# A change to a kernel

A Trainium2 kernel in raw Bass. Each change is traced through the code before it is run; then its result is given, and at the end why.

## The inputs

From the reference program:

~~~python
D_MODEL = 1024
BATCH = 1
SEQ = 256
DEPTH = 2
N_A_LAYERS = DEPTH // 2
N_B_LAYERS = DEPTH - N_A_LAYERS
RET_HEADS = 4
RET_QK_DIM = D_MODEL // RET_HEADS
RET_V_DIM = 2 * RET_QK_DIM
RET_CHUNK = 128
RET_ROT_BASE = 10000.0
ATT_HEADS = 8
ATT_HEAD_DIM = D_MODEL // ATT_HEADS
ROPE_DIM = ATT_HEAD_DIM // 4
ROPE_THETA = 500000.0
MOBA_BLOCK = 256
MOBA_TOPK = 3
MOBA_Q_CHUNK = 32
N_GROUPS = 4
EXPERTS_PER_GROUP = 4
D_EXPERT = D_MODEL // 2
EXPERT_TOPK = 2
NORM_EPS = 1e-6
DEPTH_2 = 4
N_MIXERS = 3
MEM_LEN = 256
EPS = 1e-6
DA_HEADS = 8
DA_QK_DIM = 64
DA_V_DIM = 2 * DA_QK_DIM
Q_BLOCK = 128
REL_BUCKETS = 32
REL_MAX_DIST = 128
HG_EXPAND = 128
HG_HEADS = D_MODEL // HG_EXPAND
HG_V_DIM = D_MODEL // HG_HEADS
HG_CHUNK = 64
SG_CHUNK = 128
SG_GROUPS = 8
SG_WIDTH = D_MODEL
SG_GROUP_DIM = SG_WIDTH // SG_GROUPS
CA_HEADS = 4
CA_HEAD_DIM = D_MODEL // CA_HEADS
D_FF = int(math.ceil(8 * D_MODEL / 3 / 256)) * 256
N_A = (DEPTH_2 + 2) // 3
N_B = (DEPTH_2 + 1) // 3
def setup_inputs(seed=0):
    out = dict(first_inputs(seed))
    for name, value in second_inputs(seed + 1).items():
        if name != "x":
            out[name + "_2"] = value
    return out
def setup_inputs(seed=0):
    import zlib
    import numpy as np
    out = dict(_drawn_inputs(seed))
    spreads = {}
    factors = {'attn_norm': 3.715,
     'router_expert_b': 7.304,
     'norm_cross_2': 8.0,
     'norm_mem_2': 8.0,
     'norm_final_2': 2.796,
     'da_lk1_2': 3.289,
     'da_lk2_2': 5.79,
     'da_subln_2': 3.051,
     'hg_lower_bounds_2': 4.706,
     'hg_onorm_2': 5.927,
     'sg_vnorm_2': 8.0}
    for name, (base, spread) in spreads.items():
        noise = np.random.default_rng([zlib.crc32(name.encode()), seed]).standard_normal(out[name].shape)
        drawn = base * np.exp(spread * noise) if base else spread * noise
        out[name] = __import__('jax').numpy.asarray(drawn.astype(out[name].dtype))
    for name, factor in factors.items():
        out[name] = (out[name] * factor).astype(out[name].dtype)
    return out
~~~

## The kernel

This version passes the check below. Parts that the changes do not touch are left out, as marked.

~~~python
from contextlib import ExitStack
import math
import concourse.bass as bass
import numpy as np
from concourse import mybir
F32 = mybir.dt.float32
F32R = mybir.dt.float32r
U32 = mybir.dt.uint32
ALU = mybir.AluOpType
ACT = mybir.ActivationFunctionType
AX = mybir.AxisListType
P = 128
S = 256
T = S // P
D = 1024
KC = D // P
EPS = 1e-6
WIDE = 512
PIECE = 1024
WP = KC * WIDE // PIECE
KP = KC // WP
FU = 256
DP = FU // P
D_FF = int(math.ceil(8 * D / 3 / 256)) * 256
FFN_UNITS = D_FF // FU
GROUPS, EXPERTS, D_EXPERT = 4, 4, D // 2
MOE_UNITS = GROUPS * EXPERTS * D_EXPERT // FU
PER_EXPERT = D_EXPERT // FU
ROUTER = GROUPS + GROUPS * EXPERTS
# ... lines 30 to 37 left out
SLOTS = P // 2
ALL = GROUPS * EXPERTS
# ... lines 40 to 49 stand in the diff
    first, each = {"cross": (4, (4, 4, 4, 0)), "diff": (4, (2, 2, 2, 2, 2, 2, 0, 0)),
                   "moba": (2, (1, 1, 1, 1, 1, 1, 0, 0))}[s.which]
    ends = [first + sum(each[:j + 1]) for j in range(len(each))]
# ... lines 53 to 62 left out
        self.wide, self.out, self.down, self.turn, self.norm, self.h, self.soft, self.heads, self.mixed = (
            count[k] for k in COUNTED)
        self.chunk, self.src, self.blocks, self.width, self.col = chunk, src, blocks, width, col
        self.halves, self.units, self.moe, self.last = halves, units, moe, last
        self.func, self.fused, self.hook, self.early = func, fused, hook, early
        self.n_heads, self.comps, self.chunks, self.dv = n_heads, comps, chunks, dv
        self.causal, self.scale, self.which, self.layer = causal, scale, which, layer
# ... lines 70 to 73 left out
    def add(kind, turns="", what=(), **counted):
        stages.append(Stage(kind, c, **dict(what)))
        for k, v in counted.items():
            c[k] += v
        for m in turns:
            c["turn"] += 1
            TURNS.append(m)
# ... lines 81 to 90 left out
    def gated(units, moe, last=False):
        n = units if moe is None else 0
        add("gated", what=dict(units=units, moe=moe, last=last), wide=n, out=n, down=n, h=1)
    def softmax(heads, comps, chunks, dv, causal, width, which, layer, v_blocks=2, chunk=0):
# ... lines 95 to 174 left out
TURNS = []
PLAN, TOTAL = plan()
# ... lines 177 to 182 stand in the diff
def moes_ahead(n):
    return sum(p.kind == "gated" and p.moe is not None and p.wide <= n for p in PLAN)
# ... lines 185 to 188 left out
def build(nc, dram, out):
    ctx = ExitStack()
    with ctx:
        def sb(name, words, dt=F32):
            return ctx.enter_context(nc.sbuf_tensor(name, [P, words], dt))
        def sem(name):
            return ctx.enter_context(nc.semaphore(name))
# ... lines 196 to 202 left out
        xh = sb("xh", 2 * KC * S, F32R)
        xl = sb("xl", 2 * KC * S, F32R)
        h = sb("h", T * D)
        proj = sb("proj", T * 6144)
        qk = sb("qk", 2 * KC * S)
        y = sb("y", T * D)
        tmp = sb("tmp", T * D)
        table = sb("table", 1536)
        gain = sb("gain", D)
        hidden_h, hidden_l = sb("hidden_h", T * FU, F32R), sb("hidden_l", T * FU, F32R)
        ident = sb("ident", P)
        stat = sb("stat", 192)
        comb = sb("comb", T * ALL)
        lam = sb("lam", 4)
        largest = sb("largest", 1, mybir.dt.int32)
# ... lines 218 to 222 left out
        yv = y[:, :].rearrange("p (t d) -> p t d", t=T)
# ... lines 224 to 226 left out
        bank = [ctx.enter_context(nc.psum_tensor(f"bank{b}", [P, 512], F32)) for b in range(8)]
        skew = nc.dram_tensor("skew", (8 * P * 385,), F32).ap()
        bias_dram = nc.dram_tensor("bias_dram", (8 * 384,), F32).ap()
        def at_of(b):
            at = (b // 2) * 4096 + (b % 2) * 512
# ... lines 232 to 241 left out
        def by_chunk(b):
            return b[:, :].rearrange("p (k m) -> p k m", k=4)
        def hidden_of(s, u):
            if isinstance(u, int) and u == s.units - 1:
                return xh[:, 0:T * FU], xl[:, 0:T * FU]
            return hidden_h[:, :], hidden_l[:, :]
        def moe_wide(u, i):
            if u == 0:
                return stage_w[:, :] if i else proj[:, 0:WP * PIECE]
            return pair_w[i][:, :]
        def moe_down(u, i):
# ... lines 253 to 270 stand in the diff
        landed_d = [sem(f"landed_d{p}") for p in range(DP)]
        split_hw, split_lw = sem("split_hw"), sem("split_lw")
# ... lines 273 to 275 left out
        taken = [sem("taken0"), sem("taken1")]
# ... lines 277 to 285 left out
        logits_done = sem("logits_done")
# ... lines 287 to 302 left out
            sem("hg_prod"), sem("hg_kept"), sem("hg_out"))
        sg_w_in, sg_squared, sg_w_ready, sg_mixed = (
# ... lines 305 to 322 stand in the diff
            return sum(p.kind == "gated" and p.moe is None for p in PLAN[:PLAN.index(s)]) + 1
        block = ctx.enter_context(nc.Block())
        @block.sync
        def _(sp):
            def load_wide(n, first=False, moes=0, behind=None):
                for p in range(WP):
                    if not first:
                        sp.wait_ge(split_lw, 4 * (n - 1) + p + 1)
                    if behind is not None:
                        sp.wait_ge(used_mw[1], WP * (STEPS * behind + STEPS - 2) + p + 1)
# ... lines 333 to 403 left out
        def _(pool):
            step, roots = [0], [0]
            def link(ins):
                step[0] += 1
                ins.then_inc(g_step, 1)
                pool.wait_ge(g_step, step[0])
# ... lines 410 to 432 left out
            def skew_bias():
# ... lines 434 to 436 left out
                rows = bias_dram.rearrange("(h a j) -> h a j", h=8, a=1).broadcast_to([8, P, 384])
# ... lines 438 to 476 left out
        def _(act):
            step = [0]
            def link(ins):
                step[0] += 1
                ins.then_inc(s_step, 1)
                act.wait_ge(s_step, step[0])
# ... lines 483 to 514 left out
            def linear(s):
                out_v = pv(s.width)
                func = {"": ACT.Copy, "silu": ACT.Silu, "sigmoid": ACT.Sigmoid, "gelu": ACT.Gelu}[s.func]
                def one(i):
# ... lines 519 to 563 left out
            def next_wide(s, p):
                act.wait_ge(used_mw[0], WP * (STEPS * s.moe + STEPS - 1) + p + 1)
                high_wide(s.wide, p)
# ... lines 567 to 588 stand in the diff
                    if v:
                        act.wait_ge(way.gated, v)
                    act.activation(qk[:, GATED0:GATED0 + FU], bank[4 + v % 2][:, 0:FU], ACT.Silu).then_inc(way.silu, 1)
                def hidden(v):
                    act.wait_ge(way.turned, v + 1)
                    if v:
# ... lines 595 to 611 stand in the diff
                keep_z(PAIRS - 1)
                for p in range(WP - 2, WP):
                    next_wide(s, p)
            def every(s):
                way = ways[s.moe]
                steps = STEPS * s.moe
                with act.Fori(0, PAIRS) as q:
                    for u in range(HALVES):
                        for i in range(2):
                            n = 2 * u + i
                            act.wait_ge(used_mw[i], WP * (steps + HALVES * q + u + 1))
                            for t in range(T):
                                act.activation(y[:, t * FU:(t + 1) * FU], bank[4 + t][:, 0:FU], ACT.Silu)\
                                    .then_inc(way.silu, 1)
                            act.wait_ge(way.turned, 2 * HALVES * q + n + 1)
                            act.activation(qk[:, 0:T * FU], bank[6][:, :], ACT.Copy).then_inc(way.kept, 1)
                for p in range(WP):
                    next_wide(s, p)
# ... lines 630 to 675 left out
            def attention(s):
# ... lines 677 to 719 left out
                H = s.n_heads
# ... lines 721 to 735 left out
            def keep_half(s, half):
                a = PLAN[PLAN.index(s) - 1]
                for t in range(T):
                    act.wait_ge(turned, 4 * s.turn + 2 * half + t + 1)
                    scale = table[:, GAIN0 + a.layer:GAIN0 + a.layer + 1] if a.which == "diff" else 1.0
# ... lines 741 to 766 left out
            for s in PLAN:
# ... lines 768 to 770 left out
                if s.kind == "turn":
# ... lines 772 to 779 left out
                    if s.turn == 0:
                        act.wait_ge(lam_exp, 1)
                        act.activation(lam[:, 0:4], lam[:, 0:4], ACT.Exp).then_inc(lam_exp, 1)
                elif s.kind == "prenorm" and s.src == "mem":
                    act.wait_ge(lb_exp, 1)
                    act.activation(stat[:, 128:160], stat[:, 128:160], ACT.Exp).then_inc(lb_exp, 1)
# ... lines 786 to 789 left out
                elif s.kind == "gated":
                    if s.moe is not None:
                        for t in range(T):
                            act.wait_ge(logits_turned, 2 * s.moe + t + 1)
# ... lines 794 to 801 stand in the diff
                        with act.Else():
                            every(s)
# ... lines 804 to 811 left out
                elif s.kind == "values":
                    for t in range(T):
                        act.wait_ge(taken[t], s.out)
# ... lines 815 to 822 left out
        def _(dve):
            step, roots = [0], [0]
            vec = nc.vector
            def link(ins):
                step[0] += 1
                ins.then_inc(v_step, 1)
                dve.wait_ge(v_step, step[0])
            def signal(what, at=190):
                vec.memset(stat[:, at:at + 1], 0.0).then_inc(what, 1)
# ... lines 832 to 865 left out
            def scale(s, t):
# ... lines 867 to 908 left out
            def linear(s):
                out_v = pv(s.width)
                def one(i):
# ... lines 912 to 935 left out
            def residual(s):
                nxt = after(s)
                def add(t, half, i):
                    if t == 0:
                        dve.wait_ge(rows0_done, s.wide + i + 1)
                    else:
                        dve.wait_ge(used_w, WP * (s.wide + i + 1))
                    hs = hv[:, t, half * WIDE:(half + 1) * WIDE]
                    vec.tensor_tensor(hs, hs, bank[4 + t][:, :], ALU.add).then_inc(taken[t], 1)
# ... lines 945 to 976 left out
                dve.wait_ge(taken[1], s.out + 2)
# ... lines 978 to 981 left out
                scale(nxt, 1)
                if dense and after(nxt).early:
                    low_wide(s.wide + 1 + i, WP - 1)
            def keep_early(s):
# ... lines 986 to 1094 stand in the diff
                        dve.wait_ge(way.scattered, 4 * q + i + 1)
                        if q:
                            dve.wait_ge(way.added, 4 * (q - 1) + i + 1)
                        hs = hv[:, t, half * WIDE:(half + 1) * WIDE]
                        vec.tensor_tensor(hs, hs, scatter_bank(i)[:, :], ALU.add).then_inc(way.added, 1)
                def gate(v):
                    dve.wait_ge(way.silu, v + 1)
                    if v:
                        dve.wait_ge(way.turned, v)
# ... lines 1104 to 1127 stand in the diff
                next_wide(s, WP - 2)
# ... lines 1129 to 1137 stand in the diff
                            n = 2 * u + i
                            for t in range(T):
                                dve.wait_ge(way.silu, 4 * HALVES * q + 2 * n + t + 1)
                                vec.scalar_tensor_tensor(
                                    out=y[:, 512 + t * FU:512 + (t + 1) * FU], in0=y[:, t * FU:(t + 1) * FU],
                                    scalar=comb[:, bass.ds(2 * q + (t * ALL + i), 1)], in1=bank[4 + t][:, FU:2 * FU],
                                    op0=ALU.mult, op1=ALU.mult).then_inc(way.gated, 1)
                            dve.wait_ge(used_md[i], DP * (steps + HALVES * q + u + 1))
                            for t in range(T):
                                for half in range(2):
                                    hs = hv[:, t, half * WIDE:(half + 1) * WIDE]
                                    vec.tensor_tensor(hs, hs, bank[2 * t + half][:, :], ALU.add).then_inc(way.added, 1)
                for p in range(WP):
                    next_wide(s, p)
                dve.wait_ge(way.added, 4 * MOE_UNITS)
            def gated(s):
# ... lines 1154 to 1165 stand in the diff
                def gate(u, t):
                    dve.wait_ge(silu_done, 2 * (s.down + u) + t + 1)
                    up, sl = bank[4 + t][:, FU:2 * FU], y[:, t * FU:(t + 1) * FU]
                    o = y[:, 512 + t * FU:512 + (t + 1) * FU]
                    vec.tensor_tensor(o, sl, up, ALU.mult).then_inc(taken[t], 1)
# ... lines 1171 to 1262 left out
            def attention(s):
# ... lines 1264 to 1271 left out
                H, C = s.n_heads, s.comps
                def masked(i):
# ... lines 1274 to 1277 left out
                    lg, b = proj[:, SOFT0 + (i % 2) * 512:], bank[4 + i % 2]
                    m = proj[:, BIAS0 + j * S:BIAS0 + (j + 1) * S] if s.which == "diff" else table[:, CAUSAL0:CAUSAL0 + S]
                    for t in range(T):
                        best = stat[:, 16 + 2 * i + t:17 + 2 * i + t]
# ... lines 1282 to 1288 left out
                def combine(j):
# ... lines 1290 to 1295 left out
                    for t in range(T):
                        n = P * (t + 1)
                        e0, e1 = (tmp[:, ((j % 2) * 2 + c) * 512 + t * S:][:, 0:n] for c in range(2))
# ... lines 1299 to 1547 left out
        def _(pe):
# ... lines 1549 to 1678 left out
            def router(s):
# ... lines 1680 to 1690 left out
                for t in range(T):
                    pe.wait_ge(logits_kept, 2 * s.moe + t + 1)
                    mm = pe.transpose(bank[7][:, t * ROUTER:(t + 1) * ROUTER], tmp[0:ROUTER, 1024 + t * P:1024 + (t + 1) * P],
                                      ident[0:ROUTER, 0:ROUTER])
                mm.then_inc(used_router, 1)
                pe.wait_ge(grouped, s.moe + 1)
# ... lines 1697 to 1737 stand in the diff
                        for k in range(KP):
# ... lines 1739 to 1745 stand in the diff
                def turn_hidden(v):
# ... lines 1747 to 1752 stand in the diff
                    mm.then_inc(way.turned, 1)
                def down(v):
# ... lines 1755 to 1762 stand in the diff
                            for i in range(2):
                                half = slice(i * SLOTS, (i + 1) * SLOTS)
                                mm = pe.matmul(bank[side][half, :], qk[:, HIDDEN0 + p * P:][:, half],
                                               moe_down(u, i)[:, p * PIECE + side * WIDE:][:, 0:WIDE],
# ... lines 1767 to 1801 stand in the diff
                def unit(q, u, i):
                    n = 2 * u + i
                    for t in range(T):
                        x = slice(t * P, (t + 1) * P)
                        for p in range(WP):
                            pe.wait_ge(landed_mw[u][p], 32 * (q + (PAIRS * s.moe + 1)))
# ... lines 1808 to 2107 left out
    both = np.concatenate([gate.reshape(D, n, FU), up.reshape(D, n, FU)], axis=2)
# ... lines 2109 to 2113 left out
    wide, down = [], []
# ... lines 2115 to 2136 left out
    half = dim // 2
# ... lines 2138 to 2184 left out
    wide, down = _streams(a)
# ... lines 2186 to 2208 left out
~~~

## The check

Each version is built for the chip and then run in the instruction-level simulator with its race detector on. The run must end, and the outputs must be finite and agree with the reference within bounds. A version can fail by a data race, a semaphore race, a deadlock, NaN or inf, wrong values, a read of memory that it has not written, or a refusal by the build. The simulator fills memory that was never written with NaN and refuses most reads of bytes that still belong to an earlier tile.

## Change 1, to the kernel above

~~~diff
--- before.py
+++ after.py
@@ -40,10 +40,10 @@
 PAIRS = ALL // 2
 HALVES = MOE_UNITS // PAIRS // 2
 STEPS = HALVES * PAIRS
-PICK0, SLOT0, PICKW0, GATED0, HIDDEN0 = 0, 2048, 2816, 3328, 3840
-SEL0, RANK0 = 192, 224
+GATED0, HIDDEN0 = 2048, 2560
+SEL0, RANK0, SLOTW0 = 192, 224, 256
 HEADS0 = 144
-Z0, X0 = 6144, 7168
+X0 = 6144
 COUNTED = ("wide", "out", "down", "turn", "norm", "h", "soft", "heads", "mixed")
 PIECES = T * WP
 def v_pieces(s):
@@ -177,6 +177,14 @@
 def kept(m):
     n = sum(4 if k == "s" else 2 for k in TURNS[:m])
     return n
+def gather_at(v):
+    return {0: 1, 1: 2, 2: 3, 4: 4, 6: 5, 8: 6, 10: 7}.get(v)
+def turn_at(v):
+    return 0 if v == 1 else v // HALVES if v and v % HALVES == 0 else None
+def scatter_at(v):
+    return (v - 3) // HALVES if v % HALVES and v >= 3 else None
+def issued(at, v):
+    return sum(at(w) is not None for w in range(v))
 def moe_of(s):
     m = PLAN[PLAN.index(s) + 3]
     return m.moe if m.kind == "gated" else None
@@ -253,18 +261,31 @@
             if u == 0:
                 return stage_d[:, :] if i else proj[:, WP * PIECE:(WP + DP) * PIECE]
             return pair_d[i][:, :]
-        def moe_x(q):
-            return tmp[:, KC * P:2 * KC * P] if q % 2 else proj[:, X0:X0 + KC * P]
-        def picks(q, t):
-            return qk[:, PICK0 + t * ALL * SLOTS + q * P:][:, 0:P]
-        def weighted(q, t):
-            return qk[:, PICKW0 + (q % 2) * S + t * P:][:, 0:P]
+        def moe_x(r):
+            return qk[:, 0:KC * S] if r % 2 == 0 else proj[:, X0:X0 + KC * S]
+        def gathered_part(e, b):
+            if e < 2:
+                return moe_x(0).rearrange("p (k m) -> p k m", k=KC)[:, 4 * b:4 * b + 4, e * P:(e + 1) * P]
+            at = (4 * (e % 2) + 2 * b) * S
+            return moe_x(e // 2)[:, at:at + 2 * S]
+        def gathered_bank(e, b):
+            return by_chunk(bank[2 + b]) if e < 2 else bank[2 + b][:, :]
+        def picks(t, at, n):
+            return xh[:, t * ALL * SLOTS + at:][:, 0:n]
+        def y_high(t):
+            return xh[:, KC * S + t * D:KC * S + (t + 1) * D]
+        def y_low(t):
+            return xl[:, KC * S + t * D:KC * S + (t + 1) * D]
         def slots(q):
-            return qk[:, SLOT0 + (q % 3) * S:SLOT0 + (q % 3 + 1) * S]
+            return (hidden_l if q % 2 else hidden_h)[:, 0:S]
         def scatter_bank(i):
             return bank[(2, 3, 7, 2)[i]]
-        def z_half(half):
-            return proj[:, Z0 + half * WIDE:Z0 + (half + 1) * WIDE]
+        def z_high(half):
+            return xl[:, half * WIDE:(half + 1) * WIDE]
+        def z_low(half):
+            return xl[:, D + half * WIDE:D + (half + 1) * WIDE]
+        def slot_weight(q):
+            return tmp[:, SLOTW0 + q:SLOTW0 + q + 1]
         def columns(s, i):
             return slice(s.col, s.col + WIDE) if s.blocks == 1 else bass.ds(s.col + i * WIDE, WIDE)
         landed_w = [sem(f"landed_w{p}") for p in range(WP)]
@@ -305,18 +326,22 @@
             sem("sg_w_in"), sem("sg_squared"), sem("sg_w_ready"), sem("sg_mixed"))
         stored, out_stored = sem("stored"), sem("out_stored")
         table_free = sem("table_free")
-        grouped, ranked, counted = sem("grouped"), sem("ranked"), sem("counted")
+        grouped, totaled, ranked, counted = sem("grouped"), sem("totaled"), sem("ranked"), sem("counted")
         landed_mw = [[sem(f"landed_mw{u}{p}") for p in range(WP)] for u in range(HALVES)]
         landed_md = [[sem(f"landed_md{u}{p}") for p in range(DP)] for u in range(HALVES)]
         used_mw = [sem(f"used_mw{i}") for i in range(2)]
         used_md = [sem(f"used_md{i}") for i in range(2)]
         class Way:
             def __init__(self, n):
-                self.picked, self.gathered, self.slots_kept = sem(f"picked{n}"), sem(f"gathered{n}"), sem(f"slots_kept{n}")
+                self.picked, self.gathered = sem(f"picked{n}"), sem(f"gathered{n}")
+                self.y_high, self.y_split = sem(f"y_high{n}"), sem(f"y_split{n}")
+                self.slots_turned, self.slots_kept = sem(f"slots_turned{n}"), sem(f"slots_kept{n}")
+                self.weights, self.weighed, self.weights_kept = (
+                    sem(f"weights{n}"), sem(f"weighed{n}"), sem(f"weights_kept{n}"))
                 self.x_left, self.x_right = sem(f"x_left{n}"), sem(f"x_right{n}")
                 self.silu, self.gated, self.turned, self.kept = (
                     sem(f"moe_silu{n}"), sem(f"moe_gated{n}"), sem(f"moe_turned{n}"), sem(f"moe_kept{n}"))
-                self.z_left, self.z_right = sem(f"z_left{n}"), sem(f"z_right{n}")
+                self.z_high, self.z_low = sem(f"z_high{n}"), sem(f"z_low{n}")
                 self.scattered, self.added = sem(f"scattered{n}"), sem(f"added{n}")
         ways = [Way(n) for n in range(2)]
         def down0(s):
@@ -567,22 +592,27 @@
             def sparse(s):
                 way = ways[s.moe]
                 steps = STEPS * s.moe
-                def keep_gathered(q):
-                    act.wait_ge(way.gathered, 3 * q + 1)
+                def keep_gathered(e):
+                    act.wait_ge(way.gathered, 2 * e + 1)
+                    if e >= 4:
+                        for i in range(2):
+                            act.wait_ge(used_mw[i], WP * (steps + 4 * (e // 2 - 1)))
+                    act.activation(gathered_part(e, 0), gathered_bank(e, 0), ACT.Copy).then_inc(way.x_left, 1)
+                def keep_slots(q):
+                    act.wait_ge(way.slots_turned, q + 1)
                     if q >= 2:
-                        for i in range(2):
-                            act.wait_ge(used_mw[i], WP * (steps + HALVES * (q - 1)))
-                    act.activation(moe_x(q)[:, 0:WIDE], bank[2][:, :], ACT.Copy).then_inc(way.x_left, 1)
-                    act.wait_ge(way.gathered, 3 * q + 3)
-                    if q >= 3:
-                        act.wait_ge(way.scattered, 4 * (q - 2))
+                        act.wait_ge(way.scattered, 4 * (q - 1))
                     act.activation(slots(q), bank[7][:, 0:S], ACT.Copy).then_inc(way.slots_kept, 1)
                 def keep_z(q):
                     for i in range(2):
                         act.wait_ge(used_md[i], DP * (steps + HALVES * (q + 1)))
                     if q:
                         act.wait_ge(way.scattered, 4 * q)
-                    act.activation(z_half(0), bank[0][:, :], ACT.Copy).then_inc(way.z_left, 1)
+                    else:
+                        act.wait_ge(way.weights_kept, 1)
+                    for half in range(2):
+                        act.activation(z_high(half), bank[half][:, :], ACT.Copy, scale=slot_weight(q))\
+                            .then_inc(way.z_high, 1)
                 def silu(v):
                     for i in range(2):
                         act.wait_ge(used_mw[i], WP * (steps + v + 1))
@@ -595,17 +625,19 @@
                         for i in range(2):
                             act.wait_ge(used_md[i], DP * (steps + v))
                     act.activation(qk[:, HIDDEN0:HIDDEN0 + FU], bank[6][:, 0:FU], ACT.Copy).then_inc(way.kept, 1)
+                for t in range(T):
+                    act.activation(y_high(t), yv[:, t, :], ACT.Copy).then_inc(way.y_high, 1)
                 keep_gathered(0)
                 for v in range(STEPS):
-                    q = v // HALVES
                     if v:
                         hidden(v - 1)
                     silu(v)
-                    if v % HALVES == 0:
-                        if q:
-                            keep_z(q - 1)
-                        if q + 1 < PAIRS:
-                            keep_gathered(q + 1)
+                    if v and v % HALVES == 0:
+                        keep_z(v // HALVES - 1)
+                    if gather_at(v) is not None:
+                        keep_gathered(gather_at(v))
+                    if turn_at(v) is not None:
+                        keep_slots(turn_at(v))
                 hidden(STEPS - 1)
                 for p in range(WP - 2):
                     next_wide(s, p)
@@ -794,8 +826,7 @@
                             act.activation(tmp[0:ROUTER, 1024 + t * P:1024 + (t + 1) * P], bank[6 - t][0:ROUTER, t * P:(t + 1) * P],
                                            ACT.Copy).then_inc(logits_kept, 1)
                         act.wait_ge(logits_done, 2 * s.moe + 1)
-                        act.activation(stat[:, 0:8], stat[:, 0:8], ACT.Exp)
-                        act.activation(stat[:, 8:10], stat[:, 8:10], ACT.Exp).then_inc(logits_done, 1)
+                        act.activation(stat[:, 0:16], stat[:, 0:16], ACT.Exp).then_inc(logits_done, 1)
                         act.wait_ge(counted, s.moe + 1)
                         with act.If(act.value_load(largest[0:1, 0:1], min_val=0, max_val=S) < SLOTS + 1):
                             sparse(s)
@@ -986,109 +1017,122 @@
                 if after(s).early:
                     keep_split(after(s).turn, after(s).chunk, range(2))
             def route(s):
+                ROWS = 1 + GROUPS
                 lg = stat[:, 16:16 + T * ROUTER].rearrange("p (t n) -> p t n", t=T)
+                all_rows = stat[:, 16:16 + T * ROUTER].rearrange("p (r c) -> p r c", r=T * ROWS)
                 pg = stat[:, 0:8].rearrange("p (t g) -> p t g", t=T)
-                dv2 = stat[:, 8:10].rearrange("p (t g) -> p t g", t=T)
-                rank = stat[:, 168:176].rearrange("p (t g) -> p t g", t=T)
-                def rows(a, g):
-                    return tmp[:, a:a + T * g].rearrange("p (t g) -> p t g", t=T)
-                sel, weights = rows(SEL0, ALL), comb[:, :].rearrange("p (t n) -> p t n", t=T)
-                m, km, gate, v1, v2, w1, w2 = (rows(2 * i, 1) for i in range(7))
-                key, one_g, el, e1, e2, wi, rest = (rows(16 + 8 * i, 4) for i in range(7))
-                prod = rows(128, 16)
-                def wide(a, g):
-                    return a.broadcast_to([P, T, g])
+                dv = stat[:, 8:16].rearrange("p (t g) -> p t g", t=T)
+                rank = stat[:, 168:172].rearrange("p (r c) -> p r c", r=1).broadcast_to([P, T * ROWS, 4])
+                def rows(a):
+                    return tmp[:, a:a + T * ROUTER].rearrange("p (r c) -> p r c", r=T * ROWS)
+                def tops(a):
+                    return tmp[:, a:a + T * ROWS].rearrange("p (r c) -> p r c", c=1)
+                key, one1, one2 = (rows(T * ROUTER * n) for n in range(3))
+                rest, both = rows(T * ROUTER * 3), rows(T * ROUTER * 3)
+                top1, top2, km = (tops(160 + T * ROWS * n) for n in range(3))
+                def wide(a):
+                    return a.broadcast_to([P, T * ROWS, 4])
                 def best(values, top, one):
                     link(vec.tensor_reduce(top, values, AX.X, ALU.max))
-                    link(vec.tensor_tensor(key, values, wide(top, 4), ALU.is_equal))
+                    link(vec.tensor_tensor(key, values, wide(top), ALU.is_equal))
                     link(vec.tensor_tensor(key, key, rank, ALU.mult))
                     link(vec.tensor_reduce(km, key, AX.X, ALU.max))
-                    link(vec.tensor_tensor(one, key, wide(km, 4), ALU.is_equal))
-                for t in range(T):
-                    for g in range(4):
-                        ins = vec.memset(stat[:, 168 + 4 * t + g:169 + 4 * t + g], float(4 - g))
+                    link(vec.tensor_tensor(one, key, wide(km), ALU.is_equal))
+                def by_group(a, t):
+                    return a.rearrange("p (t r) c -> p t r c", t=T)[:, t, 1:ROWS, :]
+                def group_of(t):
+                    return one1[:, t * ROWS, :]
+                for c in range(4):
+                    ins = vec.memset(stat[:, 168 + c:169 + c], float(4 - c))
                 link(ins)
                 dve.wait_ge(late_in, 64)
                 dve.wait_ge(used_router, s.moe + 1)
                 bias = stat[:, 128 + ROUTER * s.moe:128 + ROUTER * (s.moe + 1)].rearrange("p (t n) -> p t n", t=1)
                 link(vec.tensor_tensor(lg, bank[7][:, 0:T * ROUTER].rearrange("p (t n) -> p t n", t=T),
                                        bias.broadcast_to([P, T, ROUTER]), ALU.add))
-                def spread(out, e):
+                best(all_rows, top1, one1)
+                link(vec.scalar_tensor_tensor(out=rest, in0=one1, scalar=-3e38, in1=all_rows, op0=ALU.mult, op1=ALU.add))
+                best(rest, top2, one2)
+                link(vec.tensor_tensor(both, one1, one2, ALU.add))
+                def chosen(out, a):
                     for t in range(T):
                         ins = vec.tensor_tensor(
-                            out[:, t, :].rearrange("p (g e) -> p g e", g=GROUPS),
-                            one_g[:, t, :].rearrange("p (g e) -> p g e", e=1).broadcast_to([P, GROUPS, EXPERTS]),
-                            e[:, t:t + 1, :].broadcast_to([P, GROUPS, EXPERTS]), ALU.mult)
+                            out[:, t * ALL:(t + 1) * ALL].rearrange("p (g e) -> p g e", g=GROUPS),
+                            group_of(t).rearrange("p (g e) -> p g e", e=1).broadcast_to([P, GROUPS, EXPERTS]),
+                            by_group(a, t), ALU.mult)
                     return ins
-                best(lg[:, :, 0:4], m, one_g)
-                link(vec.tensor_tensor(pg, lg[:, :, 0:4], wide(m, 4), ALU.subtract))
-                ev = lg[:, :, 4:ROUTER].rearrange("p t (g e) -> p t e g", g=GROUPS)
-                pr = prod.rearrange("p t (e g) -> p t e g", e=EXPERTS)
-                for t in range(T):
-                    ins = vec.tensor_tensor(pr[:, t], ev[:, t], one_g[:, t:t + 1, :].broadcast_to([P, EXPERTS, GROUPS]),
-                                            ALU.mult)
-                link(ins)
-                link(vec.tensor_reduce(el, pr, AX.X, ALU.add))
-                best(el, v1, e1)
-                link(vec.tensor_scalar(rest, e1, 3e38, None, ALU.mult))
-                link(vec.tensor_tensor(rest, el, rest, ALU.subtract))
-                best(rest, v2, e2)
-                link(vec.tensor_tensor(dv2, v2, v1, ALU.subtract))
-                signal(logits_done)
-                link(vec.tensor_tensor(wi, e1, e2, ALU.add))
-                spread(sel, wi).then_inc(grouped, 1)
+                chosen(tmp[:, SEL0:SEL0 + T * ALL], both).then_inc(grouped, 1)
+                def per_row(a):
+                    return a.rearrange("p (t r) c -> p t (r c)", t=T)
+                m1, m2 = per_row(top1), per_row(top2)
+                vec.tensor_tensor(pg, lg[:, :, 0:4], m1[:, :, 0:1].broadcast_to([P, T, 4]), ALU.subtract)
+                vec.tensor_tensor(dv, m2[:, :, 1:ROWS], m1[:, :, 1:ROWS], ALU.subtract).then_inc(logits_done, 1)
+                dve.wait_ge(totaled, s.moe + 1)
+                link(vec.tensor_reduce(tmp[:, 280:281], bank[5][:, 0:ALL], AX.X, ALU.max))
+                vec.tensor_copy(largest[:, :], tmp[:, 280:281]).then_inc(counted, 1)
                 dve.wait_ge(logits_done, 2 * s.moe + 2)
-                link(vec.tensor_reduce(gate, pg, AX.X, ALU.add))
-                link(vec.reciprocal(gate, gate))
-                link(vec.tensor_scalar(w1, dv2, 1.0, None, ALU.add))
-                link(vec.reciprocal(w1, w1))
-                link(vec.tensor_tensor(w1, w1, gate, ALU.mult))
-                link(vec.tensor_tensor(w2, w1, dv2, ALU.mult))
-                vec.tensor_tensor(e1, e1, wide(w1, 4), ALU.mult)
-                link(vec.tensor_tensor(e2, e2, wide(w2, 4), ALU.mult))
-                link(vec.tensor_tensor(wi, e1, e2, ALU.add))
+                gate, w1, w2 = (tmp[:, a:a + 8].rearrange("p (t g) -> p t g", t=T) for a in (288, 296, 304))
+                vec.tensor_scalar(w1, dv, 1.0, None, ALU.add)
+                link(vec.tensor_reduce(gate[:, :, 0:1], pg, AX.X, ALU.add))
+                vec.reciprocal(w1, w1)
+                link(vec.reciprocal(gate[:, :, 0:1], gate[:, :, 0:1]))
                 dve.wait_ge(ranked, s.moe + 1)
-                link(vec.tensor_reduce(tmp[:, 168:169], bank[7][:, 64 + T * ALL:64 + (T + 1) * ALL], AX.X, ALU.max))
-                vec.tensor_copy(largest[:, :], tmp[:, 168:169]).then_inc(counted, 1)
-                vec.tensor_tensor(tmp[:, RANK0:RANK0 + T * ALL], bank[7][:, 64:64 + T * ALL], tmp[:, SEL0:SEL0 + T * ALL],
-                                  ALU.mult)
-                link(spread(weights, wi))
+                link(vec.tensor_tensor(tmp[:, RANK0:RANK0 + T * ALL], bank[7][:, 64:64 + T * ALL], tmp[:, SEL0:SEL0 + T * ALL],
+                                       ALU.mult))
+                def weigh():
+                    link(vec.tensor_tensor(w1, w1, gate[:, :, 0:1].broadcast_to([P, T, 4]), ALU.mult))
+                    link(vec.tensor_tensor(w2, w1, dv, ALU.mult))
+                    for one, w in ((one1, w1), (one2, w2)):
+                        for t in range(T):
+                            o = by_group(one, t)
+                            ins = vec.tensor_tensor(
+                                by_group(key if one is one1 else rest, t), o,
+                                w[:, t, :].rearrange("p (g e) -> p g e", e=1).broadcast_to([P, GROUPS, EXPERTS]), ALU.mult)
+                    link(ins)
+                    for t in range(T):
+                        ins = vec.tensor_tensor(by_group(key, t), by_group(key, t), by_group(rest, t), ALU.add)
+                    link(ins)
+                    chosen(comb, key).then_inc(ways[s.moe].weights, 1)
+                return weigh
             def next_wide(s, p):
                 dve.wait_ge(used_mw[1], WP * (STEPS * s.moe + STEPS - 1) + p + 1)
                 low_wide(s.wide, p)
-            def sparse(s):
+            def sparse(s, weigh):
                 way = ways[s.moe]
                 steps = STEPS * s.moe
                 iota = table[:, IOTA0 + 1:IOTA0 + 1 + SLOTS].rearrange("p (e n) -> p e n", e=1)
                 def pick(e0, n):
                     for t in range(T):
-                        at = PICK0 + t * ALL * SLOTS + e0 * SLOTS
                         rank = tmp[:, RANK0 + t * ALL + e0:][:, 0:n].rearrange("p (e n) -> p e n", n=1)
-                        ins = vec.tensor_tensor(qk[:, at:at + n * SLOTS].rearrange("p (e n) -> p e n", e=n),
+                        ins = vec.tensor_tensor(picks(t, e0 * SLOTS, n * SLOTS).rearrange("p (e n) -> p e n", e=n),
                                                 iota.broadcast_to([P, n, SLOTS]), rank.broadcast_to([P, n, SLOTS]),
                                                 ALU.is_equal)
                     ins.then_inc(way.picked, 1)
-                def weigh(q):
-                    if q >= 2:
-                        dve.wait_ge(way.gathered, 3 * (q - 1))
-                    for t in range(T):
-                        w = comb[:, t * ALL + 2 * q:][:, 0:2].rearrange("p (e n) -> p e n", n=1)
-                        ins = vec.tensor_tensor(weighted(q, t).rearrange("p (e n) -> p e n", e=2),
-                                                picks(q, t).rearrange("p (e n) -> p e n", e=2),
-                                                w.broadcast_to([P, 2, SLOTS]), ALU.mult)
-                    ins.then_inc(way.picked, 1)
-                def keep_gathered(q):
-                    dve.wait_ge(way.gathered, 3 * q + 2)
-                    if q >= 2:
+                def split_y(t):
+                    dve.wait_ge(way.y_high, t + 1)
+                    vec.tensor_tensor(y_low(t), yv[:, t, :], y_high(t).bitcast(F32), ALU.subtract).then_inc(way.y_split, 1)
+                def keep_weights():
+                    dve.wait_ge(way.weighed, 1)
+                    w = bank[6][:, S:S + ALL].rearrange("p (q e) -> p q e", e=2)
+                    for e in range(2):
+                        half = slice(e * SLOTS, (e + 1) * SLOTS)
+                        ins = vec.tensor_copy(tmp[half, SLOTW0:SLOTW0 + PAIRS].rearrange("p (q e) -> p q e", e=1),
+                                              w[half, :, e:e + 1])
+                    ins.then_inc(way.weights_kept, 1)
+                def keep_gathered(e):
+                    dve.wait_ge(way.gathered, 2 * e + 2)
+                    if e >= 4:
                         for i in range(2):
-                            dve.wait_ge(used_mw[i], WP * (steps + HALVES * (q - 1)))
-                    vec.tensor_copy(moe_x(q)[:, WIDE:2 * WIDE], bank[3][:, :]).then_inc(way.x_right, 1)
+                            dve.wait_ge(used_mw[i], WP * (steps + 4 * (e // 2 - 1)))
+                    vec.tensor_copy(gathered_part(e, 1), gathered_bank(e, 1)).then_inc(way.x_right, 1)
                 def keep_z(q):
-                    for i in range(2):
-                        dve.wait_ge(used_md[i], DP * (steps + HALVES * (q + 1)))
                     if q:
                         dve.wait_ge(way.scattered, 4 * q)
-                    vec.tensor_copy(z_half(1), bank[1][:, :]).then_inc(way.z_right, 1)
+                    for half in range(2):
+                        dve.wait_ge(way.z_high, 2 * q + half + 1)
+                        vec.scalar_tensor_tensor(out=z_low(half), in0=bank[half][:, :], scalar=slot_weight(q),
+                                                 in1=z_high(half).bitcast(F32), op0=ALU.mult, op1=ALU.subtract)\
+                            .then_inc(way.z_low, 1)
                 def add(q):
                     for i in range(2 * T):
                         t, half = i // 2, i % 2
@@ -1104,24 +1148,21 @@
                     vec.tensor_tensor(qk[:, GATED0 + FU:GATED0 + 2 * FU], qk[:, GATED0:GATED0 + FU],
                                       bank[4 + v % 2][:, FU:2 * FU], ALU.mult).then_inc(way.gated, 1)
                 pick(0, 2)
-                dve.wait_ge(way.picked, 1)
-                weigh(0)
                 pick(2, ALL - 2)
                 keep_gathered(0)
-                dve.wait_ge(way.picked, 3)
-                weigh(1)
+                weigh()
+                for t in range(T):
+                    split_y(t)
                 for v in range(STEPS):
-                    q = v // HALVES
                     gate(v)
-                    if v % HALVES == 0:
-                        if q:
-                            keep_z(q - 1)
-                        if q + 1 < PAIRS:
-                            keep_gathered(q + 1)
-                        if q + 2 < PAIRS:
-                            weigh(q + 2)
-                    elif q:
-                        add(q - 1)
+                    if v == 1:
+                        keep_weights()
+                    if v and v % HALVES == 0:
+                        keep_z(v // HALVES - 1)
+                    if gather_at(v) is not None:
+                        keep_gathered(gather_at(v))
+                    if scatter_at(v) is not None:
+                        add(scatter_at(v))
                 for p in range(WP - 2):
                     next_wide(s, p)
                 keep_z(PAIRS - 1)
@@ -1129,9 +1170,11 @@
                 add(PAIRS - 1)
                 next_wide(s, WP - 1)
                 dve.wait_ge(way.added, 4 * PAIRS)
-            def every(s):
+            def every(s, weigh):
                 way = ways[s.moe]
                 steps = STEPS * s.moe
+                weigh()
+                dve.wait_ge(way.weights, 1)
                 with dve.Fori(0, PAIRS) as q:
                     for u in range(HALVES):
                         for i in range(2):
@@ -1154,12 +1197,12 @@
                 if s.moe is None:
                     dense(s)
                     return
-                route(s)
+                weigh = route(s)
                 dve.wait_ge(counted, s.moe + 1)
                 with dve.If(dve.value_load(largest[0:1, 0:1], min_val=0, max_val=S) < SLOTS + 1):
-                    sparse(s)
+                    sparse(s, weigh)
                 with dve.Else():
-                    every(s)
+                    every(s, weigh)
                 for t in range(T):
                     signal(h_ready[t], 190 + t)
             def dense(s):
@@ -1697,41 +1740,65 @@
                 upto = proj[:, CUM0 + (HG_LEVELS + 1) * P:CUM0 + (HG_LEVELS + 2) * P]
                 ones = table[:, ONE0:ONE0 + 1].broadcast_to([P, P])
                 sel = [tmp[:, SEL0 + t * ALL:SEL0 + (t + 1) * ALL] for t in range(T)]
-                rank = [bank[7][:, 64 + t * ALL:64 + (t + 1) * ALL] for t in range(T + 1)]
-                pe.matmul(rank[2], ones, sel[0], start=True, stop=False)
-                pe.matmul(rank[2], ones, sel[1], start=False, stop=True)
+                rank = [bank[7][:, 64 + t * ALL:64 + (t + 1) * ALL] for t in range(T)]
+                pe.wait_ge(taken[1], s.out)
+                pe.matmul(bank[5][:, 0:ALL], ones, sel[0], start=True, stop=False)
+                pe.matmul(bank[5][:, 0:ALL], ones, sel[1], start=False, stop=True).then_inc(totaled, 1)
                 pe.matmul(rank[0], upto, sel[0], start=True, stop=True)
                 pe.matmul(rank[1], upto, sel[1], start=True, stop=False)
                 pe.matmul(rank[1], ones, sel[0], start=False, stop=True).then_inc(ranked, 1)
             def sparse(s):
                 way = ways[s.moe]
                 steps = STEPS * s.moe
-                def gather(q):
-                    pe.wait_ge(way.picked, 3 if q else 1)
+                def gather(e, v):
+                    pe.wait_ge(way.picked, 2 if e else 1)
+                    if e:
+                        pe.wait_ge(way.x_left, e)
+                        pe.wait_ge(way.x_right, e)
+                    if issued(scatter_at, v):
+                        pe.wait_ge(way.added, 4 * issued(scatter_at, v))
+                    if e >= 2:
+                        pe.wait_ge(way.y_split, T)
+                    for b in range(2):
+                        if e < 2:
+                            for k in range(4 * b, 4 * b + 4):
+                                for t in range(T):
+                                    mm = pe.matmul(bank[2 + b][:, (k % 4) * P:(k % 4 + 1) * P], yv[:, t, k * P:(k + 1) * P],
+                                                   picks(t, e * P, P).bitcast(F32), start=t == 0, stop=t == T - 1)
+                        else:
+                            for j in range(2):
+                                k = 4 * (e % 2) + 2 * b + j
+                                o = bank[2 + b][:, j * S:(j + 1) * S]
+                                for t in range(T):
+                                    chosen = picks(t, e // 2 * S, S)
+                                    pe.matmul(o, y_high(t)[:, k * P:(k + 1) * P], chosen, start=t == 0, stop=False)
+                                    mm = pe.matmul(o, y_low(t)[:, k * P:(k + 1) * P], chosen, start=False, stop=t == T - 1)
+                        mm.then_inc(way.gathered, 1)
+                def turn_slots(q, v):
                     if q:
-                        pe.wait_ge(way.x_left, q)
-                        pe.wait_ge(way.x_right, q)
                         pe.wait_ge(way.slots_kept, q)
-                    if q >= 3:
-                        pe.wait_ge(way.added, 4 * (q - 2))
-                    for k in range(KC):
+                    if issued(scatter_at, v):
+                        pe.wait_ge(way.added, 4 * issued(scatter_at, v))
+                    for t in range(T):
+                        mm = pe.transpose(bank[7][:, t * P:(t + 1) * P], picks(t, q * P, P).bitcast(F32), ident[:, :])
+                    mm.then_inc(way.slots_turned, 1)
+                def weigh_slots():
+                    pe.wait_ge(way.weights, 1)
+                    for q in range(PAIRS):
                         for t in range(T):
-                            mm = pe.matmul(bank[2 + k // 4][:, (k % 4) * P:(k % 4 + 1) * P],
-                                           yv[:, t, k * P:(k + 1) * P], picks(q, t), start=t == 0, stop=t == T - 1)
-                        if k % 4 == 3:
-                            mm.then_inc(way.gathered, 1)
-                    pe.wait_ge(way.picked, q + 3 if q else 2)
-                    for t in range(T):
-                        mm = pe.transpose(bank[7][:, t * P:(t + 1) * P], weighted(q, t), ident[:, :])
-                    mm.then_inc(way.gathered, 1)
+                            mm = pe.matmul(bank[6][:, S + 2 * q:S + 2 * q + 2], picks(t, q * P, P).bitcast(F32),
+                                           comb[:, t * ALL + 2 * q:t * ALL + 2 * q + 2], start=t == 0, stop=t == T - 1)
+                    mm.then_inc(way.weighed, 1)
                 def wide(v):
                     q, u = v // HALVES, v % HALVES
-                    if u == 0:
-                        pe.wait_ge(way.x_left, q + 1)
-                        pe.wait_ge(way.x_right, q + 1)
+                    e = q if q < 2 else q // 2 * 2 + 1
                     if v >= 2:
                         pe.wait_ge(way.gated, v - 1)
                     for p in range(WP):
+                        if p == 0:
+                            pe.wait_ge(way.x_left, e + 1)
+                        if p == (WP // 2 if v == 0 else 0):
+                            pe.wait_ge(way.x_right, e + 1)
                         if v and p == 1:
                             turn_hidden(v - 1)
                         pe.wait_ge(landed_mw[u][p], 32 * (PAIRS * s.moe + q + 1))
@@ -1739,7 +1806,8 @@
                             c = KP * p + k
                             for i in range(2):
                                 half = slice(i * SLOTS, (i + 1) * SLOTS)
-                                mm = pe.matmul(bank[4 + v % 2][half, :], moe_x(q)[:, c * P:(c + 1) * P][:, half],
+                                x = c * S + q % 2 * P + i * SLOTS
+                                mm = pe.matmul(bank[4 + v % 2][half, :], moe_x(q // 2)[:, x:x + SLOTS],
                                                moe_wide(u, i)[:, c * WIDE:(c + 1) * WIDE], start=c == 0, stop=c == KC - 1)
                                 if k == KP - 1:
                                     mm.then_inc(used_mw[i], 1)
@@ -1747,6 +1815,8 @@
                     pe.wait_ge(way.gated, v + 1)
                     if v:
                         pe.wait_ge(way.kept, v)
+                    if v == 1:
+                        pe.wait_ge(way.weights_kept, 1)
                     for c in range(DP):
                         o = GATED0 + FU + c * P
                         mm = pe.transpose(bank[6][:, c * P:(c + 1) * P], qk[:, o:o + P], ident[:, :])
@@ -1755,8 +1825,7 @@
                     q, u = v // HALVES, v % HALVES
                     pe.wait_ge(way.kept, v + 1)
                     if u == 0 and q:
-                        pe.wait_ge(way.z_left, q)
-                        pe.wait_ge(way.z_right, q)
+                        pe.wait_ge(way.z_low, 2 * q)
                     for p in range(DP):
                         pe.wait_ge(landed_md[u][p], 32 * (PAIRS * s.moe + q + 1))
                         for side in range(2):
@@ -1767,35 +1836,39 @@
                                                start=u == 0 and p == 0, stop=u == HALVES - 1 and p == DP - 1)
                                 if side:
                                     mm.then_inc(used_md[i], 1)
-                def scatter(q):
-                    pe.wait_ge(way.z_left, q + 1)
-                    pe.wait_ge(way.z_right, q + 1)
-                    n = min(q + 3, PAIRS)
+                def scatter(q, v):
+                    n = 1 + issued(gather_at, v)
                     pe.wait_ge(way.x_left, n)
                     pe.wait_ge(way.x_right, n)
-                    pe.wait_ge(way.slots_kept, n)
-                    if q == PAIRS - 1:
+                    pe.wait_ge(way.slots_kept, issued(turn_at, v))
+                    if q:
                         pe.wait_ge(way.added, 4 * q)
                     for i in range(2 * T):
                         t, half = i // 2, i % 2
+                        if t == 0:
+                            pe.wait_ge(way.z_low, 2 * q + half + 1)
                         if i == 3:
                             pe.wait_ge(way.added, 4 * q + 1)
-                        pe.matmul(scatter_bank(i)[:, :], slots(q)[:, t * P:(t + 1) * P], z_half(half),
-                                  start=True, stop=True).then_inc(way.scattered, 1)
-                gather(0)
+                        chosen = slots(q)[:, t * P:(t + 1) * P]
+                        pe.matmul(scatter_bank(i)[:, :], chosen, z_high(half), start=True, stop=False)
+                        pe.matmul(scatter_bank(i)[:, :], chosen, z_low(half), start=False, stop=True)\
+                            .then_inc(way.scattered, 1)
+                gather(0, 0)
                 for v in range(STEPS):
-                    q = v // HALVES
                     wide(v)
                     if v:
                         down(v - 1)
-                    if v % HALVES == 0:
-                        if q + 1 < PAIRS:
-                            gather(q + 1)
-                    elif q:
-                        scatter(q - 1)
+                    if v == 1:
+                        weigh_slots()
+                    if gather_at(v) is not None:
+                        gather(gather_at(v), v)
+                    if turn_at(v) is not None:
+                        turn_slots(turn_at(v), v)
+                    if scatter_at(v) is not None:
+                        scatter(scatter_at(v), v)
                 turn_hidden(STEPS - 1)
                 down(STEPS - 1)
-                scatter(PAIRS - 1)
+                scatter(PAIRS - 1, STEPS)
             def every(s):
                 way = ways[s.moe]
                 steps = STEPS * s.moe
~~~

### Trace

1. Hunks in order.
- Constants: qk keeps GATED0=2048 and HIDDEN0=2560. SLOTW0=256 is new in tmp, and X0 becomes 6144.
- Schedule functions gather_at, turn_at, scatter_at and issued are added.
- Helpers: moe_x alternates qk[0:2048] and proj[6144:8192]. Picks and y_high go in xh, y_low and z in xl, slots in hidden_h/hidden_l.
- Semaphores: `totaled` plus six more per Way.
- ACT sparse: y_high, keep_gathered by part, keep_slots, scaled keep_z. ACT also takes one Exp over stat[0:16].
- DVE route: all ten rows of four at once, the count from bank 5, and a deferred weigh. DVE sparse: picks, split_y, keep_weights, z_low. `every` calls weigh.
- PE: totals in bank 5, gather in F32 or F32R, turn_slots, weigh_slots into bank 6[256:272], two-term scatter.

2. Sizes. MOE_UNITS=32, PAIRS=8, HALVES=2, STEPS=16, WP=4, DP=2, ROUTER=20.
- xh has 4096 words: picks 0:2048, y_high 2048:4096.
- xl: z_high 0:1024, z_low 1024:2048, y_low 2048:4096.
- hidden_h holds 512 words and slots need 256. proj holds 12288, so 8192 fits.
- In tmp: key 0:40, one1 40:80, one2 80:120, rest 120:160, tops 160:190, SEL 192:224, RANK 224:256, slot weights 256:264, then 280, 288:312. They are disjoint except rest/both, where `both` is written after the linked best(rest).
- No SBUF is added.

3. Does batched routing keep the arithmetic? Row 5t holds group logits and rows 5t+1..5t+4 hold each group's experts. `rest = one1 * -3e38 + all_rows` stays finite, and top2-top1 is at most 0, so its exp is at most 1. The chosen group is one1 row 5t, which multiplies the expert rows in `chosen`. w1=gate/(1+dv) and w2=w1*dv match the old formulas. weigh overwrites key and rest after their last use. Unlinked writes such as pg are followed by an incrementing DVE instruction, and the Trainium skill gives VectorE as a strict FIFO. The next reader waits on the later one, so the routing closes.

4. Is bank 5 free for the totals? PE waits `taken[1], s.out`, and `logits_kept` has already covered ACT's read of bank[6 - t]. DVE reads bank 5 before incrementing counted. wide(1) is the next write there and follows gather(0), whose wait on picked comes after that DVE read. The Trainium skill allows access to different banks at once, so the rank matmuls in bank 7 beside this read are safe. counted now precedes ranked. DVE still waits ranked before reading bank 7, and PE's own matmuls are in program order. ACT after counted writes only y_high before its wait on gathered. SP and Pool waits are left out.

5. Picks. pick(0,2) gives picked=1 and pick(2,14) gives 2. gather(0) needs experts 0 and 1, the rest wait for 2. For e<2 the four chunks per bank land through by_chunk at k*256+e*128. For e=2, k=2b+j and `at=(2*b)*S`; e=3 gives k=4..7 and at from 1024. wide reads `c * S + q % 2 * P + i * SLOTS`, the same layout. Groups in a bank open and close one after another, so a later start flag clears only bits of finished groups.

6. First trips on the queues.
- PE gather(0) makes gathered=2. wide(0) waits x_left 1, and x_right 1 at p=2. gather(1) makes gathered 4.
- DVE keep_gathered(0), weigh and split_y need only gathered 2 and y_high, already issued by ACT. gate(0) takes silu 1.
- wide(1) at p=1 turns hidden 0 after gated 1. ACT hidden(0) follows keep_gathered(1), whose gathered 3 PE has already issued. down(0) gets kept 1.
- weigh_slots waits weights, then gather(2) waits x_left and x_right 2 and y_split 2, and turn_slots(0) follows.
No cycle appears.

7. Does weigh_slots collide in bank 6? down(0) waited kept>=1, so ACT has left bank 6. DVE reads after weighed. The next PE write is turn_hidden(1) inside wide(2), behind `pe.wait_ge(way.weights_kept, 1)`. ACT's hidden(1) needs that turn. No conflict. The output is slot by two experts, and partitions 0:64 take column 0 while 64:128 take column 1, as moe_wide halves do.

8. Reuse of banks 2, 3 and 7 at v=3, 4, 5.
- scatter(0,3): n=1+3=4, so x_left and x_right 4; slots_kept 2. Part 3 waits added 1 before refilling bank 2.
- gather(4,4) and turn_slots(2,4): issued scatters=1, so added 4.
- scatter(1,5): n=5, slots_kept 3, added 4.
- gather(e) also waits both copies of part e-1.
Each earlier reader is covered.

9. Reuse of moe_x. Part 4 overwrites qk after used_mw >= 4*(steps+4), hence after v=0..3, pairs 0 and 1. Parts 6 and 7 wait for eight units, pairs 2 and 3. gather(6) is at v=8 and gather(7) at v=10, so those eight units are already issued. wide(8) needs x_left 6, from gather(5) at v=6; wide(12) needs 8, from v=10. Could a count never arrive? All eight parts are issued by then, so no.

10. Slots and z.
- keep_slots(2) waits scattered 4, when slots(0) is spent. keep_slots(7) at v=14 waits 24, reached by scatter(5) at v=13.
- keep_z(q) at v=2q+2 waits scattered 4q, issued at v=2q+1. ACT reads each bank first and DVE waits z_high 2q+half+1, so they do not read one bank together. DVE's dropped used_md wait is implied.
- down(2q) waits z_low 2q before overwriting banks 0 and 1.
- Slot weights are ordered for ACT by weights_kept, and for DVE through z_high.

11. End. turn_slots(7,14) wants slots_kept 7 and added 24. scatter(6,15) wants x_left 8, slots_kept 8, added 24. scatter(7,16) wants added 28 and z_low 15 and 16. DVE add(6) at v=15, then keep_z(7) and add(7), supply them. The final added is 32=4*PAIRS.

12. Operands. z_low has one PSUM input, an SBUF scalar and an SBUF in1. Matmuls pair F32R with F32R or bitcast F32 with F32. The high and low parts of y and of z restore the precision F32R would drop, and picks are exactly 0 or 1. Empty slots weigh 0.

13. In `every`, weigh precedes the loop with a wait on weights, and xh is not overwritten there. The earlier xh/xl readers on PE precede totaled, hence counted. Thirteen more semaphores are used; the total cannot be formed because many are left out. stat[10:16] is newly written, and its other users are unseen.

14. No printed line gives a fault. The riskiest new access is weigh_slots in bank 6, closed by `pe.wait_ge(way.weights_kept, 1)` and down(0)'s wait on kept. The forecast is a pass, with residual risk in unseen users of stat[10:16], semaphore totals and SP waits.

Verdict before the run: it passes the check (chance of passing: 83 in 100).

### Result

The version deadlocked.

~~~text
DeadlockException: Deadlock detected!
simulate(): machine quiescent with 47 timeline(s) still parked — deadlock:
  core 0 I-12257: parked on SemWait { wait: SyncWait { sync_type: semaphore, id: 107, ant_name: Some("split_lw"), wait_mode: sem_ge_imm, wait_value: Some(77), wait_reg: None }, receive_overhead_ns: 29 }
  core 0 I-1227
~~~

## Trying a fix

I-12257 waits for `split_lw` 77; if this is `load_wide`, then n=20, p=0, starved because the splitting engine has stopped. `step[0]` in the DVE program is a build-time count behind `link`, while `v_step` rises only for instructions executed. The change defers four links into `weigh()` and calls it in both branches. With base B, the sparse call waits up to B+4, but the Else call is built to wait from B+5, though at run time it raises `v_step` only to B+1. If sparse runs instead, the first link after the branches waits for B+9 while producing B+5. Either choice stops DVE. Both branches must start at the same count; each then ends at B+4. Restoring it in Else keeps `weigh` deferred. No other printed branch body calls `link`.

~~~diff
--- before.py
+++ after.py
@@ -1199,8 +1199,10 @@
                     return
                 weigh = route(s)
+                linked = step[0]
                 dve.wait_ge(counted, s.moe + 1)
                 with dve.If(dve.value_load(largest[0:1, 0:1], min_val=0, max_val=S) < SLOTS + 1):
                     sparse(s, weigh)
                 with dve.Else():
+                    step[0] = linked
                     every(s, weigh)
                 for t in range(T):
~~~

Both branches now emit waits for B+1 to B+4, and code after them expects B+5, whichever branch ran. No semaphore, buffer or instruction is added. The residual risk is a fault in later stages or the second MoE layer that the stop hid, or a link inside the left-out `low_wide`; the latter is harmless if both branches call it equally, as printed. The sparse handshakes recount cleanly, so a pass is likely. Chance of passing: 85 in 100.

The patched version passed the check.

The pass confirms that restoring the count in the Else arm closes the deadlock; the patched version was not run on a chip. It cures the fault and gives up nothing: `weigh` stays deferred in both arms. The result does not show which arm ran, so the two arms are not each proven. The wait in `load_wide` is printed and gives 77 for n=20, p=0, but that I-12257 is this wait is inferred from the value; the lines that raise `split_lw` and the body of `low_wide` are left out, so what is said of them is a guess.

## Why change 1 failed

The rule, which comes from the printed `link`, is that a running count kept in Python that rises by one for each instruction built matches its semaphore only while every counted instruction is also executed exactly once, or while alternative arms start and end at equal counts. Before the change the same arithmetic stood in `route`, ahead of the branch, so the count and `v_step` could not part there. A chip would hang too, since the increments never come (not run).

The trace in hindsight. Step 13 went wrong in what it took from "In `every`, weigh precedes the loop with a wait on weights": the words describe the code, but in the failing version the `link` count of that arm starts from the end of the other arm's. Step 6 leaves out the `v_step` waits of weigh; inside the sparse arm they are met, so its order there holds, but it does not carry the count past the arm. Both followed `way` semaphores and never expanded `link`, as if its number always equalled the semaphore's value. Step 14 is therefore false in "No printed line gives a fault".

What should have raised the question is a helper with `step[0] += 1` that is reached by one `weigh()` call under `with dve.If(...)` and another under `with dve.Else()`. The patched version answers it by starting both arms from one saved count.

Step 1 is also false in saying that qk "keeps" GATED0=2048: the diff moves it from 3328 to 2048, and HIDDEN0 from 3840 to 2560.

To carry over. When code that waits on a build-time running count moves into the arms of a runtime If/Else, write down the count after building each arm and the semaphore value after executing only one. They must agree for the waits inside the arm and for the first wait after the join.
